# Strassen down-projection: exchange of the hidden-row sums and the row differences between the Pool and Vector engines

A Trainium2 kernel in raw Bass, reviewed for correctness before it was run.

## The reference

~~~python
import jax, jax.numpy as jnp
from jax import lax
import numpy as np
import math
D_MODEL = 1024
BATCH = 1
SEQ = 512
DEPTH = 1
MIX_WIDTH = D_MODEL
POOL_WIDTH = D_MODEL // 4
POOL_WINDOWS = (2, 4, 8, 16)
POOL_GROUP = POOL_WIDTH // len(POOL_WINDOWS)
HEAD_DIM = 64
ATTN_WIDTH = MIX_WIDTH - POOL_WIDTH
N_HEADS = ATTN_WIDTH // HEAD_DIM
DILATED_CONFIGS = ((128, 1), (512, 4), (2048, 16))
BLOCK = 128
ROPE_THETA = 10000.0
IN_WIDTH = POOL_WIDTH + 3 * ATTN_WIDTH
_FF_RAW = -(-8 * D_MODEL // 3)
D_FF = ((_FF_RAW + 255) // 256) * 256
EPS = 1e-6
def rms_norm(x, g):
    xf = x.astype(jnp.float32)
    y = xf * lax.rsqrt(jnp.mean(xf * xf, axis=-1, keepdims=True) + EPS)
    return (y * g.astype(jnp.float32)).astype(x.dtype)
def rope(x, pos):
    half = x.shape[-1] // 2
    freqs = ROPE_THETA ** (-jnp.arange(half, dtype=jnp.float32) * (2.0 / x.shape[-1]))
    ang = pos.astype(jnp.float32)[:, None] * freqs[None, :]
    cos = jnp.cos(ang)[None, :, None, :]
    sin = jnp.sin(ang)[None, :, None, :]
    xf = x.astype(jnp.float32)
    x1, x2 = xf[..., :half], xf[..., half:]
    out = jnp.concatenate([x1 * cos - x2 * sin, x2 * cos + x1 * sin], axis=-1)
    return out.astype(x.dtype)
def multi_scale_pool(u, w_pool, pool_scale):
    B, S, _ = u.shape
    ug = u.astype(jnp.float32).reshape(B, S, len(POOL_WINDOWS), POOL_GROUP)
    csum = lax.cumsum(ug, axis=1)
    t = jnp.arange(S)
    outs = []
    for gi, win in enumerate(POOL_WINDOWS):
        cg = csum[:, :, gi]
        shifted = jnp.pad(cg, ((0, 0), (win, 0), (0, 0)))[:, :S]
        cnt = jnp.minimum(t + 1, win).astype(jnp.float32)[None, :, None]
        outs.append((cg - shifted) / cnt - ug[:, :, gi])
    d = jnp.stack(outs, axis=2)
    y = jnp.einsum('bsgc,gcd->bsgd', d, w_pool.astype(jnp.float32))
    y = y.reshape(B, S, POOL_WIDTH) * pool_scale.astype(jnp.float32)
    return y.astype(u.dtype)
def dilated_branch(q, k, v, window, dilation):
    B, S, H, Dh = q.shape
    L = S // dilation
    nb = -(-L // BLOCK)
    Lp = nb * BLOCK
    w_sub = window // dilation
    def to_sub(a):
        a = a.reshape(B, L, dilation, H, Dh).transpose(0, 2, 1, 3, 4)
        return jnp.pad(a, ((0, 0), (0, 0), (0, Lp - L), (0, 0), (0, 0)))
    qs = to_sub(q).reshape(B, dilation, nb, BLOCK, H, Dh)
    kp = jnp.pad(to_sub(k), ((0, 0), (0, 0), (BLOCK, 0), (0, 0), (0, 0)))
    vp = jnp.pad(to_sub(v), ((0, 0), (0, 0), (BLOCK, 0), (0, 0), (0, 0)))
    def band(a):
        prev = a[:, :, :Lp].reshape(B, dilation, nb, BLOCK, H, Dh)
        cur = a[:, :, BLOCK:].reshape(B, dilation, nb, BLOCK, H, Dh)
        return jnp.concatenate([prev, cur], axis=3)
    kb, vb = band(kp), band(vp)
    scale = 1.0 / np.sqrt(Dh).astype(np.float32)
    s = jnp.einsum('brnqhd,brnkhd->brnhqk', qs.astype(jnp.float32), kb.astype(jnp.float32)) * scale
    qi = jnp.arange(BLOCK)[:, None]
    kj = jnp.arange(2 * BLOCK)[None, :]
    dist = qi + BLOCK - kj
    blk = jnp.arange(nb)[:, None, None]
    valid = (dist >= 0) & (dist <= w_sub) & (blk * BLOCK + kj - BLOCK >= 0)
    s = jnp.where(valid[None, None, :, None], s, -jnp.inf)
    m = jnp.max(s, axis=-1, keepdims=True)
    e = jnp.exp(s - m)
    den = jnp.sum(e, axis=-1, keepdims=True)
    lse = (m + jnp.log(den))[..., 0]
    o = jnp.einsum('brnhqk,brnkhd->brnqhd', e / den, vb.astype(jnp.float32))
    o = o.reshape(B, dilation, Lp, H, Dh)[:, :, :L].transpose(0, 2, 1, 3, 4).reshape(B, S, H, Dh)
    lse = lse.transpose(0, 1, 2, 4, 3).reshape(B, dilation, Lp, H)[:, :, :L]
    lse = lse.transpose(0, 2, 1, 3).reshape(B, S, H)
    return o, lse
def dilated_attention(q, k, v):
    outs, lses = [], []
    for window, dilation in DILATED_CONFIGS:
        o, lse = dilated_branch(q, k, v, window, dilation)
        outs.append(o)
        lses.append(lse)
    w = jax.nn.softmax(jnp.stack(lses, axis=0), axis=0)
    o = jnp.sum(w[..., None] * jnp.stack(outs, axis=0), axis=0)
    return o.astype(q.dtype)
def first_inputs(seed: int = 0) -> dict:
    key = jax.random.key(seed)
    ks = jax.random.split(key, 13)
    f32 = jnp.float32
    nrm = lambda k, shape, s: jax.random.normal(k, shape, f32) * s
    return {
        "x": jax.random.normal(ks[0], (BATCH, SEQ, D_MODEL), f32),
        "ln_pre_mix": 1.0 + nrm(ks[1], (DEPTH, D_MODEL), 0.05),
        "w_in": nrm(ks[2], (DEPTH, D_MODEL, IN_WIDTH), D_MODEL ** -0.5),
        "w_pool": nrm(ks[3], (DEPTH, len(POOL_WINDOWS), POOL_GROUP, POOL_GROUP), POOL_GROUP ** -0.5),
        "pool_scale": 1.0 + nrm(ks[4], (DEPTH, POOL_WIDTH), 0.1),
        "w_out": nrm(ks[5], (DEPTH, MIX_WIDTH, D_MODEL), MIX_WIDTH ** -0.5),
        "ln_post_mix": 1.0 + nrm(ks[6], (DEPTH, D_MODEL), 0.05),
        "ln_pre_ffn": 1.0 + nrm(ks[7], (DEPTH, D_MODEL), 0.05),
        "w_gate": nrm(ks[8], (DEPTH, D_MODEL, D_FF), D_MODEL ** -0.5),
        "w_up": nrm(ks[9], (DEPTH, D_MODEL, D_FF), D_MODEL ** -0.5),
        "w_down": nrm(ks[10], (DEPTH, D_FF, D_MODEL), D_FF ** -0.5),
        "ln_post_ffn": 1.0 + nrm(ks[11], (DEPTH, D_MODEL), 0.05),
    }
def first_block(x, ln_pre_mix, w_in, w_pool, pool_scale, w_out, ln_post_mix,
              ln_pre_ffn, w_gate, w_up, w_down, ln_post_ffn):
    B, S, _ = x.shape
    pos = jnp.arange(S)
    for l in range(DEPTH):
        h = rms_norm(x, ln_pre_mix[l])
        proj = h @ w_in[l]
        u_pool = proj[..., :POOL_WIDTH]
        q = proj[..., POOL_WIDTH:POOL_WIDTH + ATTN_WIDTH].reshape(B, S, N_HEADS, HEAD_DIM)
        k = proj[..., POOL_WIDTH + ATTN_WIDTH:POOL_WIDTH + 2 * ATTN_WIDTH].reshape(B, S, N_HEADS, HEAD_DIM)
        v = proj[..., POOL_WIDTH + 2 * ATTN_WIDTH:].reshape(B, S, N_HEADS, HEAD_DIM)
        q, k = rope(q, pos), rope(k, pos)
        pool_out = multi_scale_pool(u_pool, w_pool[l], pool_scale[l])
        attn_out = dilated_attention(q, k, v).reshape(B, S, ATTN_WIDTH)
        mix = jnp.concatenate([pool_out, attn_out], axis=-1) @ w_out[l]
        x = x + rms_norm(mix, ln_post_mix[l])
        h = rms_norm(x, ln_pre_ffn[l])
        f = (jax.nn.silu(h @ w_gate[l]) * (h @ w_up[l])) @ w_down[l]
        x = x + rms_norm(f, ln_post_ffn[l])
    return x
CHUNK = 64
Q_BLOCK = 128
H_DIFF = 4
H_FOX = 6
H_CHUNK = 6
N_PREV_CHUNKS = 8
REL_CLIP = 128
D_FF_2 = 2816
CONV_WIDTH = 3
PLE_DIM = 256
NEG_INF = -1e30
W_DIFF = H_DIFF * HEAD_DIM
W_FOX = H_FOX * HEAD_DIM
W_CHUNK = H_CHUNK * HEAD_DIM
MIX_WIDTH_2 = W_DIFF + W_FOX + W_CHUNK
IN_SIZES = (W_DIFF,) * 5 + (W_FOX,) * 3 + (H_FOX,) + (W_CHUNK,) * 3
IN_COLS = sum(IN_SIZES)
IN_SPLITS = tuple(int(c) for c in np.cumsum(IN_SIZES)[:-1])
ALIBI_SLOPES = tuple(2.0 ** (-8.0 * (h + 1) / H_DIFF) for h in range(H_DIFF))
def rms_norm_2(x, g):
    xf = x.astype(jnp.float32)
    y = xf * lax.rsqrt(jnp.mean(xf * xf, axis=-1, keepdims=True) + EPS)
    return (y * g.astype(jnp.float32)).astype(x.dtype)
def split_heads(t, n_heads):
    return t.reshape(t.shape[0], t.shape[1], n_heads, HEAD_DIM)
def query_blocks(q):
    b, s = q.shape[0], q.shape[1]
    q = q.reshape((b, s // Q_BLOCK, Q_BLOCK) + q.shape[2:])
    return jnp.swapaxes(q, 0, 1)
def merge_blocks(o):
    nb, b, qb, h, d = o.shape
    return jnp.swapaxes(o, 0, 1).reshape(b, nb * qb, h * d)
def diff_attention(q1, q2, k1, k2, v, lam, subln_g, lam_init):
    S = k1.shape[1]
    slopes = jnp.asarray(ALIBI_SLOPES, jnp.float32)
    kpos = jnp.arange(S)
    scale = HEAD_DIM ** -0.5
    def block(args):
        q1b, q2b, blk = args
        qpos = blk * Q_BLOCK + jnp.arange(Q_BLOCK)
        dist = jnp.abs(qpos[:, None] - kpos[None, :]).astype(jnp.float32)
        bias = -slopes[:, None, None] * dist
        allowed = (kpos[None, :] // CHUNK) <= (qpos[:, None] // CHUNK)
        def probs(qb, k):
            s = jnp.einsum('bqhd,bkhd->bhqk', qb, k).astype(jnp.float32) * scale + bias
            s = jnp.where(allowed, s, NEG_INF)
            return jax.nn.softmax(s, axis=-1)
        a = probs(q1b, k1) - lam * probs(q2b, k2)
        return jnp.einsum('bhqk,bkhd->bqhd', a.astype(v.dtype), v)
    nb = S // Q_BLOCK
    o = lax.map(block, (query_blocks(q1), query_blocks(q2), jnp.arange(nb)))
    o = rms_norm_2(o, subln_g) * (1.0 - lam_init)
    return merge_blocks(o)
def forgetting_attention(q, k, v, log_f):
    B, S, H, _ = q.shape
    F = jnp.cumsum(log_f, axis=1)
    F_k = jnp.transpose(F, (0, 2, 1))
    F_q = jnp.transpose(query_blocks(F), (0, 1, 3, 2))
    kpos = jnp.arange(S)
    scale = HEAD_DIM ** -0.5
    def block(args):
        qb, fq, blk = args
        qpos = blk * Q_BLOCK + jnp.arange(Q_BLOCK)
        s = jnp.einsum('bqhd,bkhd->bhqk', qb, k).astype(jnp.float32) * scale
        s = s + fq[..., None] - F_k[:, :, None, :]
        allowed = kpos[None, :] <= qpos[:, None]
        s = jnp.where(allowed, s, NEG_INF)
        pr = jax.nn.softmax(s, axis=-1)
        return jnp.einsum('bhqk,bkhd->bqhd', pr.astype(v.dtype), v)
    nb = S // Q_BLOCK
    o = lax.map(block, (query_blocks(q), F_q, jnp.arange(nb)))
    return merge_blocks(o)
def chunk_band(t):
    b, s, h, d = t.shape
    nc = s // CHUNK
    tc = t.reshape(b, nc, CHUNK, h, d)
    tp = jnp.pad(tc, ((0, 0), (N_PREV_CHUNKS, 0), (0, 0), (0, 0), (0, 0)))
    return jnp.concatenate([tp[:, j:j + nc] for j in range(N_PREV_CHUNKS + 1)], axis=2)
def chunk_attention(q, k, v, rel_table):
    B, S, H, d = q.shape
    nc = S // CHUNK
    band_len = (N_PREV_CHUNKS + 1) * CHUNK
    qc = q.reshape(B, nc, CHUNK, H, d)
    kb = chunk_band(k)
    vb = chunk_band(v)
    qq = np.arange(CHUNK)[:, None]
    kk = np.arange(band_len)[None, :]
    rel = N_PREV_CHUNKS * CHUNK + qq - kk
    idx = np.clip(rel, -REL_CLIP, REL_CLIP) + REL_CLIP
    bias = rel_table[:, idx].astype(jnp.float32)
    key_chunk = (jnp.arange(nc)[:, None] - N_PREV_CHUNKS
                 + (jnp.arange(band_len) // CHUNK)[None, :])
    valid = (key_chunk >= 0)[:, None, None, :]
    s = jnp.einsum('bcqhd,bckhd->bchqk', qc, kb).astype(jnp.float32) * (HEAD_DIM ** -0.5) + bias
    s = jnp.where(valid, s, NEG_INF)
    pr = jax.nn.softmax(s, axis=-1)
    o = jnp.einsum('bchqk,bckhd->bcqhd', pr.astype(v.dtype), vb)
    return o.reshape(B, S, H * d)
def conv_gated_mlp(h, w_up, conv_w, conv_b, w_down):
    u = h @ w_up
    S = u.shape[1]
    up = jnp.pad(u, ((0, 0), (CONV_WIDTH - 1, 0), (0, 0)))
    c = conv_b
    for j in range(CONV_WIDTH):
        c = c + conv_w[j] * up[:, j:j + S]
    gate, val = jnp.split(c, 2, axis=-1)
    return (jax.nn.silu(gate) * val) @ w_down
def second_inputs(seed: int = 0) -> dict:
    key = jax.random.key(seed)
    ks = jax.random.split(key, 20)
    f32 = jnp.float32
    nrm = lambda k, shape, s: jax.random.normal(k, shape, f32) * s
    gain = lambda k, shape: 1.0 + 0.05 * jax.random.normal(k, shape, f32)
    return {
        "x": jax.random.normal(ks[0], (BATCH, SEQ, D_MODEL), f32),
        "p": jax.random.normal(ks[1], (DEPTH, BATCH, SEQ, PLE_DIM), f32),
        "ln_mix": gain(ks[2], (DEPTH, D_MODEL)),
        "w_in": nrm(ks[3], (DEPTH, D_MODEL, IN_COLS), D_MODEL ** -0.5),
        "qk_gain": gain(ks[4], (DEPTH, 6, HEAD_DIM)),
        "lam_params": nrm(ks[5], (DEPTH, 4, HEAD_DIM), 0.1),
        "subln_gain": gain(ks[6], (DEPTH, HEAD_DIM)),
        "fgate_bias": jax.random.uniform(ks[7], (DEPTH, H_FOX), f32, 1.0, 4.0),
        "rel_bias": nrm(ks[8], (DEPTH, H_CHUNK, 2 * REL_CLIP + 1), 0.1),
        "w_out": nrm(ks[9], (DEPTH, MIX_WIDTH_2, D_MODEL), MIX_WIDTH_2 ** -0.5),
        "ln_ffn": gain(ks[10], (DEPTH, D_MODEL)),
        "w_up": nrm(ks[11], (DEPTH, D_MODEL, 2 * D_FF_2), D_MODEL ** -0.5),
        "conv_w": nrm(ks[12], (DEPTH, CONV_WIDTH, 2 * D_FF_2), CONV_WIDTH ** -0.5),
        "conv_b": nrm(ks[13], (DEPTH, 2 * D_FF_2), 0.02),
        "w_down": nrm(ks[14], (DEPTH, D_FF_2, D_MODEL), D_FF_2 ** -0.5),
        "ln_ple": gain(ks[15], (DEPTH, D_MODEL)),
        "w_ple_gate": nrm(ks[16], (DEPTH, D_MODEL, D_MODEL), D_MODEL ** -0.5),
        "w_ple_proj": nrm(ks[17], (DEPTH, PLE_DIM, D_MODEL), PLE_DIM ** -0.5),
    }
def second_block(x, p, ln_mix, w_in, qk_gain, lam_params, subln_gain, fgate_bias, rel_bias,
              w_out, ln_ffn, w_up, conv_w, conv_b, w_down, ln_ple, w_ple_gate, w_ple_proj):
    h = x
    for i in range(DEPTH):
        hn = rms_norm_2(h, ln_mix[i])
        z = hn @ w_in[i]
        (q1, q2, k1, k2, va, qf, kf, vf, fg, qc, kc, vc) = jnp.split(z, IN_SPLITS, axis=-1)
        g = qk_gain[i]
        q1 = rms_norm_2(split_heads(q1, H_DIFF), g[0])
        q2 = rms_norm_2(split_heads(q2, H_DIFF), g[0])
        k1 = rms_norm_2(split_heads(k1, H_DIFF), g[1])
        k2 = rms_norm_2(split_heads(k2, H_DIFF), g[1])
        va = split_heads(va, H_DIFF)
        lp = lam_params[i].astype(jnp.float32)
        lam_init = 0.8 - 0.6 * math.exp(-0.3 * i)
        lam = jnp.exp(jnp.sum(lp[0] * lp[1])) - jnp.exp(jnp.sum(lp[2] * lp[3])) + lam_init
        o_a = diff_attention(q1, q2, k1, k2, va, lam, subln_gain[i], lam_init)
        qf = rms_norm_2(split_heads(qf, H_FOX), g[2])
        kf = rms_norm_2(split_heads(kf, H_FOX), g[3])
        vf = split_heads(vf, H_FOX)
        log_f = jax.nn.log_sigmoid(fg.astype(jnp.float32) + fgate_bias[i].astype(jnp.float32))
        o_b = forgetting_attention(qf, kf, vf, log_f)
        qc = rms_norm_2(split_heads(qc, H_CHUNK), g[4])
        kc = rms_norm_2(split_heads(kc, H_CHUNK), g[5])
        vc = split_heads(vc, H_CHUNK)
        o_c = chunk_attention(qc, kc, vc, rel_bias[i])
        h = h + jnp.concatenate([o_a, o_b, o_c], axis=-1) @ w_out[i]
        h = h + conv_gated_mlp(rms_norm_2(h, ln_ffn[i]), w_up[i], conv_w[i], conv_b[i], w_down[i])
        gate = jax.nn.sigmoid(rms_norm_2(h, ln_ple[i]) @ w_ple_gate[i])
        h = h + (p[i] @ w_ple_proj[i]) * gate
    return h
def setup_inputs(seed=0):
    out = dict(first_inputs(seed))
    for name, value in second_inputs(seed + 1).items():
        if name != "x":
            out[name + "_2"] = value
    return out
def reference(
    x, ln_pre_mix, w_in, w_pool, pool_scale, w_out, ln_post_mix, ln_pre_ffn, w_gate, w_up,
    w_down, ln_post_ffn, p_2, ln_mix_2, w_in_2, qk_gain_2, lam_params_2, subln_gain_2,
    fgate_bias_2, rel_bias_2, w_out_2, ln_ffn_2, w_up_2, conv_w_2, conv_b_2, w_down_2, ln_ple_2,
    w_ple_gate_2, w_ple_proj_2,
):
    x = first_block(
        x, ln_pre_mix, w_in, w_pool, pool_scale, w_out, ln_post_mix, ln_pre_ffn, w_gate, w_up,
        w_down, ln_post_ffn,
    )
    return second_block(
        x, p_2, ln_mix_2, w_in_2, qk_gain_2, lam_params_2, subln_gain_2, fgate_bias_2,
        rel_bias_2, w_out_2, ln_ffn_2, w_up_2, conv_w_2, conv_b_2, w_down_2, ln_ple_2,
        w_ple_gate_2, w_ple_proj_2,
    )
_drawn_inputs = setup_inputs
def setup_inputs(seed=0):
    import zlib
    import numpy as np
    out = dict(_drawn_inputs(seed))
    spreads = {}
    factors = {'qk_gain_2': 3.888,
     'lam_params_2': 8.0,
     'subln_gain_2': 5.3,
     'rel_bias_2': 8.0,
     'conv_b_2': 6.306,
     'ln_ple_2': 38.568,
     'ln_ffn_2': 3.699}
    for name, (base, spread) in spreads.items():
        noise = np.random.default_rng([zlib.crc32(name.encode()), seed]).standard_normal(out[name].shape)
        drawn = base * np.exp(spread * noise) if base else spread * noise
        out[name] = __import__('jax').numpy.asarray(drawn.astype(out[name].dtype))
    for name, factor in factors.items():
        out[name] = (out[name] * factor).astype(out[name].dtype)
    return out
~~~

## The kernel before

This version passed the check below.

Parts that the change does not touch are left out, as marked.

~~~python
from contextlib import ExitStack
import numpy as np
import concourse.bass as bass
from concourse import mybir
P = 128
S = 512
T = S // P
D = 1024
KB = D // P
FF = 2816
MT = FF // P
HD = 64
EPS = 1e-6
ROOT = 1.0 / 32
CW = 256
RB = 2
CHUNK = KB * CW
QUARTER = CHUNK // 4
KIB = 1024
HALF = 256
BIG = 3.0e38
MASKED = -1.0e30
F32 = mybir.dt.float32
F32R = mybir.dt.float32r
ALU = mybir.AluOpType
ACT = mybir.ActivationFunctionType
AX = mybir.AxisListType.X
DIFF_Q1, DIFF_Q2, DIFF_K1, DIFF_K2, DIFF_V = (256 * i for i in range(5))
FOX = 1280
FOX_GATE = FOX + 3 * 384
CHK = FOX_GATE + 6
DIFF_SCALE = 1.0 - 0.2
LAM_INIT = 0.2
KH = KB // 2
PAIRS = 6
NPROB = 4
FALLING = (3, 2, 1, 0)
POOL_PARTS = 4
OUT_ORDER = ((1, 2, 0, 3), (1, 2, 3, 0))
ATTENDED = ("qkv", "d", "fox", "chk")
FIRST_TILES = ((0, 0), (0, 1), (1, 0), (1, 1), (0, 2), (0, 3), (1, 2), (1, 3))
SEVEN = 7
WHOLE = 3
N_MIXED = MT // 2 - WHOLE
LAST_TILES = ((0, 0), (1, 0), (0, 1), (1, 1), (0, 2), (0, 3), (1, 2), (1, 3))
TILE_END = (-2, 0, 3, 4)
STRASSEN = 9
STEPS = 2 * STRASSEN
PLAIN = MT // RB - STRASSEN
LEFT, RIGHT = slice(0, 512), slice(512, 1024)
BANKS = {"P1": (0, 2), "P2": (0, 2), "P6": (1, 3), "P3": (1, 3), "P5": (4, 6), "P7": (4, 6), "P4": (5, 7)}
W_QUARTER = {"P1": 0, "P5": 1, "P6": 2, "P4": 3, "P2": 0, "P3": 1, "P7": 2}
A_QUARTER = {"P1": 0, "P4": 1, "P6": 2, "P5": 3, "P2": 0, "P3": 1, "P7": 2}
W_LOW = {"P1": 1, "P5": 2, "P6": 3, "P4": 3, "P2": 1, "P3": 1, "P7": 2}
A_LOW = {"P1": 1, "P4": 1, "P5": 2, "P6": 2, "P2": 1, "P3": 2, "P7": 2}
W_PIECES = {"B11": (0, 1), "T1": (1, 2), "T2": (2, 3), "T4": (3, 4), "T24": (2, 4), "B2": (0, 2), "T3": (2, 3)}
# ... lines 57 to 74 left out
def weights_lo_at(d, i, k):
    shared = d and (i > 0 or k > 2)
    return 5 * STRASSEN * d + 3 * min(i, STRASSEN) + 2 * max(i - STRASSEN, 0) + k - shared
def rows_at(d, i, k):
    return 2 * STEPS * d + 2 * i + k
def raw_at(d, i):
# ... lines 81 to 110 left out
GATE_LOADS = 4
GATE_PIECES = [(c, t, 0, 512) for c in range(2) for t in range(T)][:-1] + [(1, T - 1, 0, 256), (1, T - 1, 256, 256)]
# ... lines 113 to 122 left out
SHIFTS = [{"act": {"S": 0.6, "out_rows": -1.98, "split": -0.42, ("split", "last"): -1.12,
# ... lines 124 to 160 left out
EARLY_LOAD = (1, 1)
class Slots:
    RANK = {kind: i for i, kind in enumerate((
# ... lines 164 to 325 left out
def two_blocks_kernel(nc, A, out):
# ... lines 327 to 331 left out
    N_OUT, N_UP = D // (RB * P), 2 * (MT // 2)
# ... lines 333 to 339 left out
    C_PP = C_DOWN2 + PLAIN
    C_GATE = C_PP + 1
    C_END = C_GATE + GATE_LOADS
# ... lines 343 to 350 left out
    G_PP = G_DOWN2 + T * PLAIN
    G_GATE = G_PP + T
# ... lines 353 to 444 left out
    with ExitStack() as ctx:
        def sb(name, shape, dt=F32):
            return ctx.enter_context(nc.sbuf_tensor(name, shape, dt))
        def sem(name):
            return ctx.enter_context(nc.semaphore(name))
# ... lines 450 to 480 left out
        ps = ctx.enter_context(nc.psum_tensor("ps", [P, 8, 512], F32))
# ... lines 482 to 502 left out
        w_sum = [at(f"w_sum{i}", kib, [P, KH, P]) for i, kib in enumerate((56, 58, 104, 106))]
        p1, p35, p5 = (at(name, kib, [P, 2, HALF]) for name, kib in (("p1", 88), ("p35", 90), ("p5", 92)))
        t_sums = [at(f"t_sum{i}", 20 + 4 * i, [P, KH, HALF]) for i in range(4)]
        t_hi = [at(f"t_hi{i}", kib, [P, KH, HALF], F32R) for i, kib in enumerate((60, 68, 76))]
        t_lo = [at(f"t_lo{i}", kib, [P, KH, HALF], F32R) for i, kib in enumerate((64, 72, 84))]
        t3_lo = at("t3_lo", 88, [P, KH, HALF], F32R)
        t4_hi = at("t4_hi", 98.5, [P, KH, HALF], F32R)
        t4_lo = [at(f"t4_lo{i}", kib, [P, KH // 2, HALF], F32R) for i, kib in enumerate((96, 106))]
        first_late_hi = at("first_late_hi", 36, [P, 2, KH, P], F32R)
        first_late_lo = at("first_late_lo", 40, [P, 2, KH, P], F32R)
        gate_p1, gate_p35, gate_p5 = (at(f"gate_p{n}", kib, [P, HALF]) for n, kib in ((1, 48), (35, 49), (5, 50)))
        t_sum_w = [at(f"t_sum_w{i}", kib, [P, 3, 512]) for i, kib in enumerate((60, 68))]
        first_two = at("first_two", 74, [P, 2, 512])
        first_copy = at("first_copy", 78, [P, 2, 512])
        row_diff = at("row_diff", 104, [P, 2, 2, HALF])
        mixT = at("mixT", 0, [P, KB, S])
        work = at("work", 16, [P, T, CW])
# ... lines 520 to 632 left out
        early_low = sem("early_low")
        raw_block = [sem("raw_block0"), sem("raw_block1")]
        w_sums = sem("w_sums")
        piece_hi = sem("piece_hi")
        piece_lo = sem("piece_lo")
        part_done = sem("part_done")
        sum_done = sem("sum_done")
        part_copied = sem("part_copied")
        late_gate_read = sem("late_gate_read")
        raw_gate = [sem("raw_gate0"), sem("raw_gate1")]
        raw_val = sem("raw_val")
        gate_w_sums = sem("gate_w_sums")
        gate_w_hi = sem("gate_w_hi")
        gate_w_lo = sem("gate_w_lo")
        val_w_hi = sem("val_w_hi")
        val_w_lo = sem("val_w_lo")
        gate_part = sem("gate_part")
        val_part = sem("val_part")
        gate_copied = sem("gate_copied")
        gate_sum = sem("gate_sum")
        gate_rest = sem("gate_rest")
        t_sum2 = sem("t_sum2")
        t_hi_done2 = sem("t_hi_done2")
        t_lo_done2 = sem("t_lo_done2")
        t_sum = sem("t_sum")
        down_raw = [sem("down_raw0"), sem("down_raw1")]
        down_sums = sem("down_sums")
        down_hi = sem("down_hi")
        down_lo = sem("down_lo")
        first_sums_lo = sem("first_sums_lo")
        rows_hi = sem("rows_hi")
        rows_lo = sem("rows_lo")
        row_sums = sem("row_sums")
        row_diffs = sem("row_diffs")
        down_part = sem("down_part")
        down_copied = sem("down_copied")
        down_summed = sem("down_summed")
        down_fixed = sem("down_fixed")
        t_hi_done = sem("t_hi_done")
        t_lo_done = sem("t_lo_done")
        N_CONST, N_HEADS = 11, 4
        EARLY_PARTS = len(columns(mixers[1].chunks[0]))
        def by_cols(slot):
            return [w[:, slot, :].rearrange("p (k n) -> p k n", k=KB) for w in (w_raw, w_hi, w_lo)]
        def by_rows(slot):
            return [w[:, slot, :].rearrange("p (k n) -> p k n", k=RB) for w in (w_raw, w_hi, w_lo)]
        def gate_weights(slot):
            return [w[:, slot, :].rearrange("p (k n) -> p k n", k=KH) for w in (w_raw, w_hi, w_lo)]
        def gate_bank(c, t, at_, wide):
            return ps[:, 0 if c and at_ else 4 * c + t, at_:at_ + wide]
        def gate_pieces(j, t):
            return [(i, at_, wide, G_GATE + T * j + t + (1 if at_ == 0 else 2))
                    for i, (c, t2, at_, wide) in enumerate(GATE_PIECES) if j == 2 * c + 1 and t == t2]
        N_BLOCK = N_UP - 4
        EARLY, LATE = C_UP1 % 2, 1 - C_UP1 % 2
        PLACE = {"S1": (EARLY, 0), "A11": (EARLY, 1), "A12": (EARLY, 2), "S4": (EARLY, 3), "S2": (LATE, 0), "S3": (LATE, 1)}
        TOK1, TOK2 = slice(0, HALF), slice(HALF, S)
        FIRST_LATE = ("S2", "A22")
        def first_late(name):
            n = FIRST_LATE.index(name)
            return first_late_hi[:, n, :, :], first_late_lo[:, n, :, :]
        def piece(w, name, e):
            slot, n = PLACE[name] if name != "A22" else (LATE, 2 + e)
            return w[:, slot, QUARTER * n:QUARTER * n + QUARTER].rearrange("p (k n) -> p k n", n=P)
        def block_of(name, e):
            m, half = int(name[1]) - 1, int(name[2]) - 1
            return by_cols((C_UP1 + e) % 2)[0][:, KH * half:KH * half + KH, P * m:P * m + P]
# ... lines 700 to 703 left out
        def turned_sum(n):
            if n < 4:
                return t_hi[n - 1][:, :, :], t_lo[n - 1][:, :, :]
            return tokens_of(h_hi, 0, TOK2), tokens_of(h_lo, 0, TOK2)
        GATE_PLACE = {"S1": 0, "S2": 0, "S3": 0, "A11": 1, "A12": 2, "S4": 3, "A22": 3}
        GATE_SLOT, VAL_SLOT = C_UP2 % 2, 1 - C_UP2 % 2
# ... lines 710 to 719 left out
        def gate_acc(name, e):
            return ps[:, {"A": 4 + e, "B": 6, "C": 7}[name], TOK1]
        def turned_sum2(n):
            return (t_hi[2][:, :, :], t3_lo[:, :, :]) if n == 3 else turned_sum(n)
# ... lines 724 to 729 left out
        def acc(name, e):
            return ps[:, {"A": 4, "B": 5, "C": 6}[name] - 4 * e, 0:HALF]
        def raw_blocks(j, e):
            return 8 * j + (16 - 8 * e)
        gate_row = ps[:, 7, :]
        late_gate = ps[:, 3, TOK2]
        early_gate = act_gate[:, 1, TOK1]
        def unsplit(half):
            return ps[:, 4 + half:8:2, :].rearrange("p t (k n) -> p t k n", n=P)
# ... lines 739 to 787 left out
        def row_quarters(st, i, first, end):
            return st[:, i % 2, :, :].rearrange("p k (h n) -> p (k h) n", n=HALF)[:, first:end, :]
        def rows_of_step(i):
            j = i % STRASSEN
            return hid[:, RB * j:RB * j + RB, :]
        def diagonal_rows(i):
            return rows_of_step(i).rearrange("p k (h n) -> p (k h) n", n=HALF)[:, 0:4:3, :]
        def kept(n):
            first = (0, 8)[n]
            return hid[:, first:first + 7:2, TOK2].rearrange("p (a h) n -> p a h n", h=2)
        def halves(row):
            return row.rearrange("p (h n) -> p h n", n=HALF)
        def bank_of(name, a):
            return ps[:, BANKS[name][a], :]
        block = ctx.enter_context(nc.Block())
        @block.sync
        def _(sp):
# ... lines 805 to 813 left out
            def down_loads(w, d, c0, slots_free):
                for i in range(STEPS):
                    src = rows(w)[i % STRASSEN]
                    if i < 2:
# ... lines 818 to 828 left out
                for n in range(PLAIN):
                    sp.wait_ge(down_sums, weight_sums_at(d, STEPS - PLAIN + n + 1, 0))
                    sp.wait_ge(down_lo, weights_lo_at(d, STEPS - PLAIN + n, 1))
                    load(c0 + n, (c0 + n) % 2, rows(w)[STRASSEN + n], rows=True)
            def out_chunks(w, c0, b):
# ... lines 834 to 921 left out
        def _(pool):
# ... lines 923 to 959 left out
            def mixer(mx):
                own_n, own_d = mx.cnt.of[mx.steps[0]]["N"], 0
                for s in mx.orders["pool"]:
# ... lines 963 to 987 left out
                    elif kind == "N":
                        u, kn = mx.unit[s[1:]], P * (s[2] + 1)
                        pool.wait_ge(rden_done, of["N"] + 1)
                        p = prob[:, u % NPROB, 0:kn]
                        pool.tensor_tensor(p, p, rden[:, u % 8:u % 8 + 1].to_broadcast([P, kn]), ALU.mult)\
                            .then_inc(normed, 1)
                    elif kind == "table":
# ... lines 995 to 1018 left out
                            lo, win = HD * s[2], 2 << (2 * m + s[2])
                            src = (spare, d)[s[2]]
                            pool.wait_ge(normed, own_n)
                            if own_d:
                                pool.wait_ge(pool_out, own_d)
                            pool.wait_ge(lo_done, lo_split[0])
                            link(pool.tensor_tensor(d[lo:lo + HD, 0:16], src[lo:lo + HD, 0:16],
                                                    pool_inv[lo:lo + HD, m, :], ALU.mult))
                            link(pool.tensor_scalar(d[lo:lo + HD, 16:S], src[lo:lo + HD, 16:S], 1.0 / win, None, ALU.mult))
                        else:
                            pool.tensor_tensor(d, d, u, ALU.subtract).then_inc(pool_out, 1)
            def gate_sums(j, first=False):
                s1, s2, s3, s4 = (gate_w_sum(n) for n in (1, 2, 3, 4))
                a11, a21, a12, a22 = (gate_block(name) for name in ("A11", "A21", "A12", "A22"))
                for half in range(2):
                    pool.wait_ge(raw_gate[half], 16 * j + 16)
                if not first:
                    pool.wait_ge(gate_w_lo, SEVEN * j)
                pool.tensor_tensor(s1, a21, a22, ALU.add).then_inc(gate_w_sums, 1)
                pool.wait_ge(gate_w_sums, 4 * j + 1)
                pool.tensor_tensor(s2, s1, a11, ALU.subtract).then_inc(gate_w_sums, 1)
                pool.wait_ge(gate_w_sums, 4 * j + 2)
                pool.tensor_tensor(s4, a12, s2, ALU.subtract).then_inc(gate_w_sums, 1)
                pool.wait_ge(gate_w_lo, SEVEN * j + 2)
                pool.tensor_tensor(s3, a11, a21, ALU.subtract).then_inc(gate_w_sums, 1)
            def down_sums_of(d, i):
                t, raw = t_sum_w[i % 2], down_raw_of(i)
                b11, b12, b21, b22 = raw[:, 0, LEFT], raw[:, 0, RIGHT], raw[:, 1, LEFT], raw[:, 1, RIGHT]
                pool.wait_ge(down_raw[down_slot(i)], raw_at(d, i))
                if i >= 2:
                    pool.wait_ge(down_lo, weights_lo_at(d, i - 1, 0))
                if i < STRASSEN:
                    pool.tensor_tensor(t[:, 0, :], b12, b11, ALU.subtract).then_inc(down_sums, 1)
                    pool.wait_ge(down_sums, weight_sums_at(d, i, 1))
                    pool.tensor_tensor(t[:, 1, :], b22, t[:, 0, :], ALU.subtract).then_inc(down_sums, 1)
                    pool.wait_ge(down_sums, weight_sums_at(d, i, 2))
                    pool.tensor_tensor(t[:, 2, :], t[:, 1, :], b21, ALU.subtract).then_inc(down_sums, 1)
                    return
                pool.tensor_tensor(t[:, 0, :], b22, b12, ALU.subtract).then_inc(down_sums, 1)
                pool.wait_ge(row_sums, STRASSEN * d + i - STRASSEN + 1)
                if i >= STRASSEN + 2:
                    pool.wait_ge(rows_lo, rows_at(d, i - 2, 2))
                rows = rows_of_step(i)
                pool.tensor_tensor(row_diff[:, i % 2, :, :], halves(rows[:, 1, :]), rows[:, 0:1, TOK1].to_broadcast([P, 2, HALF]),
                                   ALU.subtract).then_inc(row_diffs, 1)
            def first_sums_low(name, count):
                pool.wait_ge(down_hi, weights_hi_at(1, 0, count))
                return pool.tensor_tensor(down_piece(w_lo, 0, name), down_source(0, name),
                                          down_piece(w_hi, 0, name).bitcast(F32), ALU.subtract)
            def block_sums(j, e, first=False):
                s1, s2, s3, s4 = (s[:, :, :] for s in w_sum)
                a11, a21, a12, a22 = (block_of(name, e) for name in ("A11", "A21", "A12", "A22"))
                def of_load(ins):
                    return ins.then_inc(w_sums, 1)
                pool.wait_ge(raw_block[e], raw_blocks(j, e))
                if not first:
                    pool.wait_ge(piece_lo, round_done(j - 1, 2))
                elif j:
                    pool.wait_ge(piece_lo, 1)
                of_load(pool.tensor_tensor(s1, a21, a22, ALU.add))
                if not first or j:
                    pool.wait_ge(piece_lo, round_done(j, 1))
                pool.wait_ge(w_sums, 4 * j + 1)
                of_load(pool.tensor_tensor(s2, s1, a11, ALU.subtract))
                if not first:
                    pool.wait_ge(piece_lo, round_done(j - 1, 6))
                elif j:
                    pool.wait_ge(piece_lo, 4)
                pool.wait_ge(w_sums, 4 * j + 2)
                of_load(pool.tensor_tensor(s4, a12, s2, ALU.subtract))
                if not first or j:
                    pool.wait_ge(piece_lo, round_done(j, 4))
                of_load(pool.tensor_tensor(s3, a11, a21, ALU.subtract))
            for t in range(T):
                pool.wait_ge(x_squared, t + 1)
                rstd(x_rs[:, t:t + 1], x_ss[:, t:t + 1]).then_inc(x_rstd, 1)
            link(pool.memset(nid[:, :].bitcast(F32), 0.0))
            for row in (0, 32):
# ... lines 1097 to 1123 left out
            pool.wait_ge(part_done, parts_done(N_BLOCK - 1, 1))
            for i in range(1, STEPS):
                down_sums_of(0, i)
                if 3 <= i < 3 + EARLY_PARTS:
# ... lines 1128 to 1165 left out
            pool.wait_ge(gate_part, SEVEN * (N_MIXED - 1) + 5)
            for i in range(1, STEPS):
                down_sums_of(1, i)
                if i == 2:
# ... lines 1170 to 1173 left out
        def _(act):
# ... lines 1175 to 1339 left out
            def rows_high(d, i, k):
                first, end = ((0, 2), (2, 4))[k] if i < STRASSEN else ((0, 1), (1, 3))[k]
                if k == 0:
                    act.wait_ge(hid_done, MT * d + RB * (i % STRASSEN) + RB)
                    src = diagonal_rows(i) if i < STRASSEN else rows_of_step(i)[:, 1:2, TOK1]
                elif i < STRASSEN:
                    act.wait_ge(row_sums, STRASSEN * d + i + 1)
                    src = halves(rows_of_step(i)[:, 0, :])
                else:
                    act.wait_ge(row_diffs, STRASSEN * d + i - STRASSEN + 1)
                    src = row_diff[:, i % 2, :, :]
                if i >= 2:
                    act.wait_ge(down_part, quarters_free(d, i, A_QUARTER, range(first, end)))
                act.activation(row_quarters(st_hi, i, first, end), src, ACT.Copy).then_inc(rows_hi, 1)
            def first_copied(d):
                act.wait_ge(down_part, part_at(d, STRASSEN - 1, "P1"))
# ... lines 1356 to 1499 left out
            def conv_swiglu(c0, g0, hid0):
# ... lines 1501 to 1555 left out
                def mixed_pair(q, e, first=False, last=False):
                    i = q + WHOLE
                    if not first:
                        act.wait_ge(gate_part, SEVEN * q)
                        act.activation(ps[:, 1, TOK1], gate_acc("A", 1 - e), ACT.Copy).then_inc(gate_rest, 1)
                        act.wait_ge(gate_w_sums, 4 * q + 3)
                        hi("S4")
# ... lines 1563 to 1626 left out
                act.wait_ge(gate_part, SEVEN * q + 7)
                act.activation(ps[:, 1, TOK1], gate_acc("A", 1), ACT.Copy).then_inc(gate_rest, 1)
                second_tap(q, q + WHOLE)
                down_high(1, 0, "T2")
# ... lines 1631 to 1698 left out
        def _(dve):
# ... lines 1700 to 1769 left out
            def rows_of_projection(mx, s):
# ... lines 1771 to 1776 left out
                if kind == "qkv":
# ... lines 1778 to 1784 left out
                    half = HD // 2
                    dve.tensor_tensor(w, src, rope_cos[:, t:t + 1, :].to_broadcast([P, 4, HD]), ALU.mult)
                    dve.tensor_tensor(sw[:, :, 0:half], src[:, :, half:HD],
                                      rope_sin[:, t:t + 1, 0:half].to_broadcast([P, 4, half]), ALU.mult)
                    link(dve.tensor_tensor(sw[:, :, half:HD], src[:, :, 0:half],
                                           rope_sin[:, t:t + 1, half:HD].to_broadcast([P, 4, half]), ALU.mult))
                    dve.tensor_tensor(w, w, sw, ALU.add)
                elif kind == "dv":
                    dve.tensor_copy(va[:, t, :], bank[:, 0:CW]).then_inc(bank_read, 1)
                    return
                else:
# ... lines 1796 to 1799 left out
                    ins = dve.tensor_tensor(heads_of(work[:, t, :]), heads_of(bank[:, 0:CW]),
                                            qk_rs[:, r % 4, :].rearrange("p (h o) -> p h o", o=1)
                                            .to_broadcast([P, 4, HD]), ALU.mult)
                    if kind == "d":
                        ins.then_inc(bank_read, 1)
# ... lines 1805 to 1825 left out
            def combine(mx, pair):
# ... lines 1827 to 1833 left out
                dve.tensor_tensor(od[:, pair, :, :].rearrange("p t (h d) -> p (t h) d", d=HD), bank,
                                  rs_c[:, :].rearrange("p (n o) -> p n o", o=1).to_broadcast([P, 2 * T, HD]), ALU.mult)\
                    .then_inc(shared_read, 1)
            def biased_scores(mx, m, t):
# ... lines 1838 to 1943 left out
            def last_rows(src, j, c0, st0, stage, d=None):
# ... lines 1945 to 1955 left out
                    split_lo(c0 + 1, (c0 + 1) % 2, t)
                if d is not None:
                    add_kept(d, "P3", 1)
                dve.wait_ge(st_hi_done, st0 + 2)
                dve.tensor_tensor(st_lo[:, 1, :, P:S], source_rows(src, j + 1)[:, :, P:S],
                                  st_hi[:, 1, :, P:S].bitcast(F32), ALU.subtract).then_inc(st_lo_done, 1)
                if d is not None:
                    dve.wait_ge(down_part, part_at(d, STEPS - 1, "P7"))
                    for a in range(2):
                        seven = halves(bank_of("P7", a))
                        dve.tensor_tensor(halves(bank_of("P4", a)), seven, kept(0)[:, a], ALU.add)
                        dve.tensor_tensor(seven, seven, kept(1)[:, a], ALU.add).then_inc(down_fixed, 1)
            def add_kept(d, name, a):
                dve.wait_ge(down_part, part_at(d, STEPS - 1, name))
                bank = halves(bank_of(name, a))
                dve.tensor_tensor(bank, bank, kept(0)[:, a], ALU.add).then_inc(down_fixed, 1)
            def down_low(d, i, name):
                dve.wait_ge(down_hi, weights_hi_at(d, i, {"B11": 1, "T1": 2, "T24": 4, "B2": 1, "T3": 2}[name]))
                dve.tensor_tensor(down_piece(w_lo, i, name), down_source(i, name), down_piece(w_hi, i, name).bitcast(F32),
                                  ALU.subtract).then_inc(down_lo, 1)
            def rows_low(d, i, k):
                first, end = ((0, 2), (2, 4))[k] if i < STRASSEN else ((0, 1), (1, 3))[k]
                if k == 0:
                    src = diagonal_rows(i) if i < STRASSEN else rows_of_step(i)[:, 1:2, TOK1]
                else:
                    src = halves(rows_of_step(i)[:, 0, :]) if i < STRASSEN else row_diff[:, i % 2, :, :]
                dve.wait_ge(rows_hi, rows_at(d, i, k + 1))
                dve.tensor_tensor(row_quarters(st_lo, i, first, end), src, row_quarters(st_hi, i, first, end).bitcast(F32),
                                  ALU.subtract).then_inc(rows_lo, 1)
            def rows_summed(d, i):
                early, late = rows_of_step(i)[:, 0, TOK1], rows_of_step(i)[:, 0, TOK2]
                link(dve.tensor_tensor(late, late, rows_of_step(i)[:, 1, TOK2], ALU.add))
                dve.tensor_tensor(early, late, early, ALU.subtract).then_inc(row_sums, 1)
            def down_steps(d, start):
                for i in range(start, STRASSEN):
                    down_low(d, i, "B11")
                    rows_low(d, i, 0)
                    rows_summed(d, i)
                    down_low(d, i, "T1")
                    rows_low(d, i, 1)
                    down_low(d, i, "T24")
                for i in range(STRASSEN, STEPS):
                    down_low(d, i, "B2")
                    if i == STRASSEN + 1:
                        dve.wait_ge(down_part, part_at(d, STRASSEN - 1, "P6"))
                        dve.wait_ge(down_copied, 2 * d + 2)
                        for a in range(2):
                            dve.tensor_tensor(first_two[:, a, :], bank_of("P6", a), first_copy[:, a, :], ALU.add)\
                                .then_inc(down_summed, 1)
                        for a in range(2):
                            dve.wait_ge(down_summed, 4 * d + 1 + a)
                            dve.tensor_tensor(kept(0)[:, a], halves(bank_of("P5", a)), halves(first_two[:, a, :]), ALU.add)\
                                .then_inc(down_summed, 1)
                    rows_low(d, i, 0)
                    down_low(d, i, "T3")
                    rows_low(d, i, 1)
                    if i == STRASSEN + 2:
                        dve.wait_ge(down_part, part_at(d, STRASSEN - 1, "P4"))
                        for a in range(2):
                            dve.tensor_tensor(kept(1)[:, a], halves(first_two[:, a, :]), halves(bank_of("P4", a)), ALU.subtract)
            def block_swiglu():
                def lo(name, e, count):
                    dve.wait_ge(piece_hi, count)
                    dve.tensor_tensor(piece(w_lo, name, e), piece_source(name, e), piece(w_hi, name, e).bitcast(F32),
                                      ALU.subtract).then_inc(piece_lo, 1)
                def turned_lo(n):
                    hi, low = turned_sum(n)
                    dve.wait_ge(t_hi_done, n)
                    dve.tensor_tensor(low, t_sums[n - 1][:, :, :], hi.bitcast(F32), ALU.subtract).then_inc(t_lo_done, 1)
                def token_sum(n):
                    dst = by_tiles(t_sums[n - 1][:, :, :])
                    if n == 2:
                        dve.wait_ge(t_sum, 1)
                        dve.tensor_tensor(dst, unsplit(1), by_tiles(t_sums[0][:, :, :]), ALU.subtract).then_inc(t_sum, 1)
                        return
                    if n == 4:
                        dve.wait_ge(t_sum, 2)
                        hi, lo = (tokens_of(h, 1, TOK1).bitcast(F32) for h in (h_hi, h_lo))
                        link(dve.tensor_tensor(t_sums[3][:, :, :], hi, t_sums[1][:, :, :], ALU.subtract))
                        dve.tensor_tensor(t_sums[3][:, :, :], t_sums[3][:, :, :], lo, ALU.add).then_inc(t_sum, 1)
                        return
                    hi, lo = (tokens_of(h, 0, (TOK1, TOK2)[n // 2]).bitcast(F32) for h in (h_hi, h_lo))
                    link(dve.tensor_tensor(dst, unsplit(n // 2), by_tiles(hi), ALU.subtract))
                    dve.tensor_tensor(t_sums[n - 1][:, :, :], t_sums[n - 1][:, :, :], lo, ALU.subtract).then_inc(t_sum, 1)
# ... lines 2040 to 2043 left out
                def begin():
# ... lines 2045 to 2068 left out
                    dve.wait_ge(part_copied, copies_made(0, 2))
                    dve.tensor_tensor(gate_row[:, TOK1], p1[:, 0, :], acc("C", 0), ALU.add).then_inc(sum_done, 1)
                    lo("A11", 1, 8)
                    lo("S3", 0, 9)
# ... lines 2073 to 2076 left out
                def period(p, e, last=False, first=False):
                    dve.wait_ge(part_done, parts_done(p, 1))
                    dve.wait_ge(part_copied, copies_made(p, 3))
                    dve.tensor_tensor(sums_to(p, e, 0, TOK2), acc("A", e), p35[:, e, :], ALU.add).then_inc(sum_done, 1)
                    if first:
                        lo("A22", 1, 12)
# ... lines 2083 to 2100 left out
                    if e:
                        dve.wait_ge(hid_done, p + 4)
                    dve.tensor_tensor(sums_to(p + 1, 1 - e, 0, TOK1), p1[:, 1 - e, :], acc("C", 1 - e), ALU.add)\
                        .then_inc(sum_done, 1)
                    if e:
# ... lines 2106 to 2116 left out
                def second_rows(p, e):
                    dve.wait_ge(part_done, parts_done(p, 4))
                    dve.wait_ge(part_copied, copies_made(p, 1))
                    dve.tensor_tensor(sums_to(p, e, 1, TOK2), acc("A", e), p5[:, e, :], ALU.add).then_inc(sum_done, 1)
                def gated(p):
                    row = hid_row(p + 3, slice(0, S))
# ... lines 2123 to 2125 left out
                def late_gated(p):
                    row = hid_row(p + 4, TOK2)
                    dve.wait_ge(sum_done, sums_read(p, 2))
                    dve.wait_ge(gate_silu, p + 5)
                    return dve.tensor_tensor(row, row, late_gate, ALU.mult)
                def last_gated(p, e):
                    dve.wait_ge(part_done, parts_done(p, 7))
                    dve.tensor_tensor(hid_row(p + 4, TOK1), acc("A", e), early_gate, ALU.mult)\
                        .then_inc(hid_done, 1)
                begin()
# ... lines 2136 to 2138 left out
                rows_low(0, 0, 0)
                rows_summed(0, 0)
                period(N_BLOCK - 2, 0, last=True)
                p = N_BLOCK - 1
                dve.wait_ge(part_done, parts_done(p, 1))
                dve.wait_ge(part_copied, copies_made(p, 3))
                dve.tensor_tensor(hid_row(p + 3, TOK2), acc("A", 1), p35[:, 1, :], ALU.add).then_inc(sum_done, 1)
                gated(p)
                down_low(0, 1, "B11")
                rows_low(0, 1, 0)
                dve.wait_ge(part_done, parts_done(p, 2))
                dve.tensor_tensor(hid_row(p + 4, TOK2), acc("A", 1), p5[:, 1, :], ALU.add).then_inc(sum_done, 1)
                late_gated(p).then_inc(late_gate_read, 1)
                rows_summed(0, 1)
                down_low(0, 1, "T1")
                dve.wait_ge(part_done, parts_done(p, 3))
                dve.tensor_tensor(hid_row(p + 4, TOK1), acc("A", 1), early_gate, ALU.mult).then_inc(hid_done, 1)
                rows_low(0, 1, 1)
                down_low(0, 1, "T24")
            def conv_swiglu(c0, g0):
# ... lines 2159 to 2196 left out
                def token_sum(n):
                    t = t_sums[n - 1][:, :, :]
                    b11, b12, b21, b22 = ([tokens_of(h, half, tok).bitcast(F32) for h in (h_hi, h_lo)]
                                          for half, tok in ((0, TOK1), (0, TOK2), (1, TOK1), (1, TOK2)))
                    more, less = ((b12, b11), (b22, [t_sums[0][:, :, :]]), (b22, b12), (b21, [t_sums[1][:, :, :]]))[n - 1]
                    dve.wait_ge(h_lo_done, 4 * T)
# ... lines 2203 to 2210 left out
                def whole_pair(i):
# ... lines 2212 to 2231 left out
                    for m in range(2):
# ... lines 2233 to 2235 left out
                        if i == WHOLE - 1 and m == 0:
                            rows_low(1, 0, 0)
                            rows_summed(1, 0)
                    if i == 1:
                        turned_lo(2)
# ... lines 2241 to 2245 left out
                def mixed_pair(q, e, first=False, last=False):
# ... lines 2247 to 2255 left out
                    else:
                        gate_taps(i - 1, 1, 6 * i - 2)
                    add(ps[:, 0, TOK1], "C", e, gate_p1, SEVEN * q + 3, 3 * q + 2, 2 * i - 1)
                    if first:
                        lo("A22", gate_pieces_done(q, 2))
                    else:
                        gated_value(i - 1, 1, 6 * i - 1, between=("A22", gate_pieces_done(q, 2)))
                    add(ps[:, 0, TOK2], "A", e, gate_p35, SEVEN * q + 5, 3 * q + 3, 2 * i - 1)
                    lo("S3", gate_pieces_done(q, 3))
                    gate_taps(i, 0, 6 * i + 1)
                    if first:
                        turned_lo(4)
                    gated_value(i, 0, 6 * i + 2)
                    add(ps[:, 1, TOK2], "A", e, gate_p5, SEVEN * q + 6, 3 * q + 1, 2 * i)
                    if last:
                        down_low(1, 0, "B11")
# ... lines 2272 to 2359 left out
        def _(pe):
# ... lines 2361 to 2387 left out
            def by_semaphore(name):
                return {"biased": biased, "pt_lo": pt_lo_done, "pt_hi": pt_hi_done, "shared": shared_read}[name]
            def own_bank(mx, s):
                if mx.returned[s]:
                    sem_, value = mx.returned[s]
                    pe.wait_ge(by_semaphore(sem_), value)
# ... lines 2394 to 2434 left out
            def mixer(mx):
                for s in mx.orders["pe"]:
# ... lines 2437 to 2485 left out
                    elif kind == "out":
# ... lines 2487 to 2489 left out
                        def ready(k, half):
# ... lines 2491 to 2494 left out
                            elif j == 0 and k == 0:
                                name, count = mx.bank_last[2 * t + half]
                                pe.wait_ge(by_semaphore(name), count)
# ... lines 2498 to 2568 left out
                    elif kind == "PVd":
# ... lines 2570 to 2579 left out
                        mm.then_inc(shared_filled, 1)
            def row_tile(t, rows_hi, rows_lo, slot, first, last, ready=None, by_halves=False):
                _, hi, lo = by_rows(slot)
                tok = slice(P * t, P * t + P)
# ... lines 2584 to 2613 left out
            def down_part_of(d, i, name):
                pe.wait_ge(rows_lo, rows_at(d, i, A_LOW[name]))
                if (d, i) == (1, 0) and W_LOW[name] == 3:
                    pe.wait_ge(first_sums_lo, 1)
# ... lines 2618 to 2642 left out
            def up_products(c0, b, gate_read, gate0, hid0, small_turns=None):
# ... lines 2644 to 2677 left out
                for i in range(1, 2 if b == 1 else WHOLE):
                    pair(i)
            def part(bank, name, e, rows_hi, rows_lo, first, count, weights=None):
                pe.wait_ge(piece_lo, count)
                hi, lo = weights or (piece(w_hi, name, e), piece(w_lo, name, e))
# ... lines 2683 to 2710 left out
            def block_products():
# ... lines 2712 to 2722 left out
                part(acc("A", 1), "S2", 1, *turned_sum(2), False, round_done(N_BLOCK, 1))
            def gate_part_of(name, e, bank, rows_hi, rows_lo, first, count):
                pe.wait_ge(gate_w_lo, count)
                hi, lo = gate_piece(w_hi, name), gate_piece(w_lo, name)
# ... lines 2727 to 2827 left out
_INS = ['x', 'ln_pre_mix', 'w_in', 'w_pool', 'pool_scale', 'w_out', 'ln_post_mix', 'ln_pre_ffn', 'w_gate',
# ... lines 2829 to 2853 left out
def kernel(**inputs):
# ... lines 2855 to 2863 left out
    for name, a in given.items():
        arrays[f"in_{name}_dram"] = a
        A[name] = nc.dram_tensor(f"in_{name}_dram", a.shape, mybir.dt.from_np(a.dtype), kind="ExternalInput").ap()
    out = nc.dram_tensor("out_0_dram", (1, S, D), F32, kind="ExternalOutput").ap()
# ... lines 2868 to 2871 left out
~~~

## The change

The change rebalances the elementwise work of the two Strassen down projections. Most of the in-place hidden-row sums of the first nine steps move from the Vector engine into Pool's `down_sums_of`, slotted between the first and second weight sums. The row differences of the last nine steps move from Pool to the Vector engine as `rows_subtracted`, issued one step ahead into the two `row_diff` slots. A new semaphore `row_first` orders Pool's two dependent row operations.

~~~diff
--- before.py
+++ after.py
@@ -662,8 +662,9 @@
         first_sums_lo = sem("first_sums_lo")
         rows_hi = sem("rows_hi")
         rows_lo = sem("rows_lo")
         row_sums = sem("row_sums")
+        row_first = sem("row_first")
         row_diffs = sem("row_diffs")
         down_part = sem("down_part")
         down_copied = sem("down_copied")
         down_summed = sem("down_summed")
@@ -1048,20 +1049,20 @@
                 if i >= 2:
                     pool.wait_ge(down_lo, weights_lo_at(d, i - 1, 0))
                 if i < STRASSEN:
                     pool.tensor_tensor(t[:, 0, :], b12, b11, ALU.subtract).then_inc(down_sums, 1)
+                    if i >= 2 - d:
+                        pool.wait_ge(rows_lo, rows_at(d, i, 1))
+                        rows = rows_of_step(i)
+                        pool.tensor_tensor(rows[:, 0, TOK2], rows[:, 0, TOK2], rows[:, 1, TOK2], ALU.add).then_inc(row_first, 1)
+                        pool.wait_ge(row_first, (STRASSEN - 2) * d + i - 1 + d)
+                        pool.tensor_tensor(rows[:, 0, TOK1], rows[:, 0, TOK2], rows[:, 0, TOK1], ALU.subtract).then_inc(row_sums, 1)
                     pool.wait_ge(down_sums, weight_sums_at(d, i, 1))
                     pool.tensor_tensor(t[:, 1, :], b22, t[:, 0, :], ALU.subtract).then_inc(down_sums, 1)
                     pool.wait_ge(down_sums, weight_sums_at(d, i, 2))
                     pool.tensor_tensor(t[:, 2, :], t[:, 1, :], b21, ALU.subtract).then_inc(down_sums, 1)
                     return
                 pool.tensor_tensor(t[:, 0, :], b22, b12, ALU.subtract).then_inc(down_sums, 1)
-                pool.wait_ge(row_sums, STRASSEN * d + i - STRASSEN + 1)
-                if i >= STRASSEN + 2:
-                    pool.wait_ge(rows_lo, rows_at(d, i - 2, 2))
-                rows = rows_of_step(i)
-                pool.tensor_tensor(row_diff[:, i % 2, :, :], halves(rows[:, 1, :]), rows[:, 0:1, TOK1].to_broadcast([P, 2, HALF]),
-                                   ALU.subtract).then_inc(row_diffs, 1)
             def first_sums_low(name, count):
                 pool.wait_ge(down_hi, weights_hi_at(1, 0, count))
                 return pool.tensor_tensor(down_piece(w_lo, 0, name), down_source(0, name),
                                           down_piece(w_hi, 0, name).bitcast(F32), ALU.subtract)
@@ -1985,18 +1986,28 @@
             def rows_summed(d, i):
                 early, late = rows_of_step(i)[:, 0, TOK1], rows_of_step(i)[:, 0, TOK2]
                 link(dve.tensor_tensor(late, late, rows_of_step(i)[:, 1, TOK2], ALU.add))
                 dve.tensor_tensor(early, late, early, ALU.subtract).then_inc(row_sums, 1)
+            def rows_subtracted(d, i):
+                rows = rows_of_step(i)
+                if i >= STRASSEN + 2:
+                    dve.wait_ge(rows_hi, rows_at(d, i - 2, 2))
+                dve.tensor_tensor(row_diff[:, i % 2, :, :], halves(rows[:, 1, :]), rows[:, 0:1, TOK1].to_broadcast([P, 2, HALF]),
+                                  ALU.subtract).then_inc(row_diffs, 1)
             def down_steps(d, start):
                 for i in range(start, STRASSEN):
                     down_low(d, i, "B11")
                     rows_low(d, i, 0)
-                    rows_summed(d, i)
                     down_low(d, i, "T1")
                     rows_low(d, i, 1)
                     down_low(d, i, "T24")
                 for i in range(STRASSEN, STEPS):
+                    if i == STRASSEN:
+                        dve.wait_ge(row_sums, STRASSEN * d + STRASSEN)
+                        rows_subtracted(d, i)
                     down_low(d, i, "B2")
+                    if i + 1 < STEPS:
+                        rows_subtracted(d, i + 1)
                     if i == STRASSEN + 1:
                         dve.wait_ge(down_part, part_at(d, STRASSEN - 1, "P6"))
                         dve.wait_ge(down_copied, 2 * d + 2)
                         for a in range(2):
~~~

## The check

The check is the build for the chip, then a run in the instruction-level simulator with its race detector on. The run must end, and the outputs must be finite and agree with the reference within bounds. The ways it can end:

A. it passes
B. a data race: two accesses to the same memory (SBUF, PSUM or DRAM) that nothing orders, a PSUM bank conflict among them
C. a semaphore race: a wait that different increments can meet, or an increment or clear that is not ordered with a wait and can change what the wait sees
D. deadlock or hang: instructions wait on each other for ever, whether the build finds the cycle, the simulator stops, or the run times out
E. NaN or inf turns up in an output or on the way
F. wrong values: finite, but they differ from the reference by more than the check allows
G. a read of memory that was never written or still holds another tile's data, or an access out of bounds
H. the build refuses the kernel: no space, an operand or instruction that the hardware rules do not allow, or a check of the builder such as low-precision accumulation
I. the chip stops the program with an error

## The review, before the run

**Row sums on Pool: accesses.** The two operations overwrite `rows[:, 0, TOK2]` and then `rows[:, 0, TOK1]`. Earlier readers are `rows_high(d, i, 0)` on ScalarE and `rows_low(d, i, 0)` on VectorE, both over `diagonal_rows`. Pool waits `rows_lo >= rows_at(d, i, 1)`, the increment of exactly that `rows_low`. That instruction itself waited for `rows_hi`, and ScalarE waited `hid_done` before that. So the WAR hazards and the RAW on `hid` are closed.

Later readers are closed too. ScalarE waits `row_sums`, and VectorE's `rows_low(d, i, 1)` waits `rows_hi` behind ScalarE. Pool's own RAW on TOK2 is held by `row_first`.

**Counts.**
- `row_first`: d=0 runs i=2..8, and the wait is i-1, giving 1..7. d=1 runs i=1..8, and the wait is 7+i, giving 8..15. These are exact.
- `row_sums`: VectorE gives (0,0), (0,1) and (1,0); Pool gives 7 and 8. The total is 18, as before. This relies on hidden calls `down_steps(0, 2)` and `down_steps(1, 1)`, which the `2 - d` guard and the formulas match.
- `row_diffs`: step 9 on entry plus 10..17 gives nine per projection, in order.

**Two engines incrementing `row_sums`.**
- Pool's third increment needs `rows_lo` 5, which VectorE issues after `rows_summed(0, 1)`.
- VectorE's (1,0) increment follows its wait for 9.
- Pool's (1,1) increment needs `rows_lo` 39, issued after `rows_summed(1, 0)`.
- Pool cannot reach sum i+1 before ScalarE has passed its wait for sum i, because `rows_low(i, 1)` lies between.

**`row_diff` slots.** Slot `i % 2` is rewritten by step i+2. `rows_subtracted` waits `rows_hi >= rows_at(d, i - 2, 2)`, which covers ScalarE's read. VectorE's own read, `rows_low(i-2, 1)`, is one iteration earlier in program order. Same-engine WAR without a wait already occurs in `last_rows` on `seven`. VectorE's later read of its own write goes through ScalarE's `rows_hi`.

Bytes 104 to 108 KiB also hold `w_sum[2..3]` and `t4_lo[1]`. Pool's old accesses reach VectorE through `row_sums`. PE's reads reach it through `down_part`, ScalarE and `rows_hi`, well before step 9.

**`kept(0)` and `kept(1)`.** These write row 0's TOK2 at steps 10 and 11, after the wait for all nine sums. `rows_subtracted` reads only row 1 and row 0's TOK1, so there is no overlap.

**Deadlock.** Pool step i issues `t[:, 0]`, then waits for `rows_low(i, 0)`, then issues the other weight sums. VectorE reaches `rows_low(i, 0)` after step i-1 and B11 of step i. ScalarE's `rows_high(i, 0)` needs only `hid_done` and PE parts of step i-2. T1 needs `t[:, 0]`, which is already issued. A cycle needs ScalarE to run T2 of step i ahead of `rows_high(i, 0)`. Its loop is hidden, but VectorE's order is B11, rows 0, T1, rows 1, T24.

In the late steps, the wait for `row_sums` is already implied by `rows_low(8, 1)`. The `rows_hi` wait for step i+1 is already implied by `rows_low(i-1, 1)`.

**Least trusted place: Pool's second-projection tail.** PE's P4 and P6 of (1,0) wait `first_sums_lo`. If Pool produced it in the hidden `if i == 2:` body, the new wait would close a loop. Pool (1,2) would need `rows_low(1, 2, 0)`, then `rows_high`, then P4 of (1,0), then `first_sums_lo`.

The code argues against that. `down_sums_of(1, 2)` overwrites `t_sum_w[0]`, the buffer step 0's T2 and T4 sums were written to. Its wait, `weights_lo_at(1, 1, 0)` = 47, covers only B11 and T1 of (1,0). Since the earlier version passed, `first_sums_low` must precede step 2 in Pool's program.

**Removed Pool waits.** At step 17 Pool still waits `down_lo` through step 15. It loses only one `rows_low` of knowledge, and later users had to wait for steps 16 and 17 anyway.

**Numerics and legality.** Operations and operand order are unchanged and in fp32. All operands are in SBUF with full partitions. VectorE already uses the same broadcast form. There is one extra semaphore.

Chances: A 80, B 4, C 3, D 9, E 0, F 2, G 0, H 2, I 0.
Forecast: A

## The result

The version failed with a data race.

~~~text
RaceCondition: Single-core race (core 0)
WRITE(row_diff_97) without proper synchronization with prior op READ(row_diff_97) which is DVE instruction #702, but this WRITE is only synchronized with DVE instructions through #697.
Prior Instruction I-5764 : DVE TensorTensor wait:S[rows_hi]>=20 out=[dt.float32r@st_lo_51_set+1280:[[2048, 128], [1, 512]]] in=[dt.float32@row_diff_97_set+512:[[1024, 128], [1, 512]], dt.float32@st_hi_50_set+1280:[[2048, 128], [1, 512]]] op=AluOpType.subtract  update:S[rows_lo]++1
Current Instruction I-5768 : DVE TensorTensor wait:S[rows_hi]>=20 out=[dt.float32@row_diff_97_set+512:[[1024, 128], [1, 512]]] in=[dt.float32@hid_49_set+2560:[[11264, 128], [1, 512]], dt.float32@hid_49_set+2048:[[11264, 128], [0, 2], [1, 256]]] op=AluOpType.subtract  update:S[row_diffs]++1
~~~

## The repair

A later version passed the same check. Against the failing version:

~~~diff
--- before.py
+++ after.py
@@ -1984,19 +1984,19 @@
                 dve.tensor_tensor(row_quarters(st_lo, i, first, end), src, row_quarters(st_hi, i, first, end).bitcast(F32),
                                   ALU.subtract).then_inc(rows_lo, 1)
             def rows_summed(d, i):
                 early, late = rows_of_step(i)[:, 0, TOK1], rows_of_step(i)[:, 0, TOK2]
                 link(dve.tensor_tensor(late, late, rows_of_step(i)[:, 1, TOK2], ALU.add))
                 dve.tensor_tensor(early, late, early, ALU.subtract).then_inc(row_sums, 1)
             def rows_subtracted(d, i):
                 rows = rows_of_step(i)
                 if i >= STRASSEN + 2:
-                    dve.wait_ge(rows_hi, rows_at(d, i - 2, 2))
+                    dve.wait_ge(rows_lo, rows_at(d, i - 2, 2))
                 dve.tensor_tensor(row_diff[:, i % 2, :, :], halves(rows[:, 1, :]), rows[:, 0:1, TOK1].to_broadcast([P, 2, HALF]),
                                   ALU.subtract).then_inc(row_diffs, 1)
             def down_steps(d, start):
                 for i in range(start, STRASSEN):
                     down_low(d, i, "B11")
                     rows_low(d, i, 0)
                     down_low(d, i, "T1")
                     rows_low(d, i, 1)
                     down_low(d, i, "T24")
~~~

## Why

**The fault.** `rows_subtracted` writes `row_diff[:, i % 2, :, :]`. That slot was last used by step i-2, where two engines read it: ScalarE in `rows_high(d, i - 2, 1)` and VectorE itself in `rows_low(d, i - 2, 1)`. The change guards the write with `dve.wait_ge(rows_hi, rows_at(d, i - 2, 2))`. `rows_hi` is incremented by ScalarE's read, so of the two reads this wait covers only ScalarE's. Nothing but program order puts VectorE's own read before the write.

**Matching the message.** The tool shows `S[rows_hi]>=20` on both instructions. `rows_at(0, 9, 2)` is 0 + 18 + 2 = 20.
- The prior instruction is `rows_low(0, 9, 1)`. It reads `row_diff` slot 1 (offset 512) and increments `rows_lo`.
- The current one is `rows_subtracted(0, 11)`. Step 11 uses rows 4 and 5 of `hid`, at offsets 2048 and 2560, as printed, and slot 11 % 2 = 1.

**Program order on VectorE.** Trip 9 of the second loop issues, in order:
- `rows_subtracted(0, 9)`
- `down_low(0, 9, "B2")`
- `rows_subtracted(0, 10)`
- `rows_low(0, 9, 0)`
- `down_low(0, 9, "T3")`
- `rows_low(0, 9, 1)`

Trip 10 then issues `down_low(0, 10, "B2")` and `rows_subtracted(0, 11)`. Counting back from #702 as `rows_low(0, 9, 1)`, #697 is `rows_subtracted(0, 9)`, if only tensor instructions are numbered.

That fits the rest of the message. `rows_hi` reaches 20 by `rows_high(0, 9, 1)`, which itself waited for `row_diffs` to reach 1. That increment belongs to `rows_subtracted(0, 9)`. The chain through ScalarE therefore proves VectorE complete only up to that instruction, and the read at #702 is later. The wait for 20 was also already met before #702 could start, so repeating it says nothing about #702.

**How the change introduced it.** While the write was on Pool, its guard was `pool.wait_ge(rows_lo, rows_at(d, i - 2, 2))`. That waited for VectorE's read and, through it, for ScalarE's. The move to VectorE replaced `rows_lo` by `rows_hi` and dropped the wait for VectorE's read.

**The repair.** One line changes: the wait becomes `dve.wait_ge(rows_lo, rows_at(d, i - 2, 2))`. In the printed code only `rows_low` increments `rows_lo`, twice per step. Its 20th increment is `rows_low(0, 9, 1)`, since steps 0 to 8 give 18 and step 9 gives 19 and 20.

The wait now proves that the slot's last VectorE reader is complete. It still covers ScalarE, because that reader waited for `rows_hi` 20. The awaited increment is always earlier in VectorE's own program (trip i-2, while the write is issued in trip i-1), so it cannot deadlock on itself. This adds the missing order rather than hiding the accesses.

Everything else in the change stays, and the repaired version passed. That includes the row sums on Pool, `row_first`, and the one-step-ahead issue.

**Not settled.** `last_rows` reads `seven` and overwrites it in the next VectorE instruction with no printed wait, and that passed. `seven` is in PSUM, and the writing instruction also reads `seven` itself. The evidence does not show which rule of the checker separates the two cases.

## On a chip

Harm on a chip is not shown. The VectorE page of the Trainium skill ("VectorE: DVE Perf Modes") measures stale data for a same-engine read after an unwaited write, and says one intervening VectorE operation removes it. This case is a write after a read with `down_low(0, 10, "B2")` between, so it may be only the checker that objects, though the page gives no measurement for that order.

## The review in hindsight

The review reached the exact place, under "`row_diff` slots", and closed it wrongly. The step was: "VectorE's own read, `rows_low(i-2, 1)`, is one iteration earlier in program order. Same-engine WAR without a wait already occurs in `last_rows` on `seven`." It took one accepted pair as showing that program order was enough here. That pair is an in-place update in PSUM, while this one rewrites an SBUF slot from other sources.

The code gave contrary signs. The removed Pool line waited on `rows_lo`, and the new line waits on `rows_hi`. The kernel also often orders one engine against itself: `link(...)` in `rows_summed`, `dve.wait_ge(down_summed, 4 * d + 1 + a)`, and the new `row_first`. Those are weaker signs: they guard reads after writes, and the body of `link` is not printed.

The review also wrote that the `rows_hi` wait "is already implied by `rows_low(i-1, 1)`". That showed the wait added nothing beyond what the reader itself had waited for, so it could not prove that reader complete.

The counts of `row_first`, `row_sums` and `row_diffs`, the Pool accesses and the absence of a deadlock were judged in line with the repaired version's pass. The place named as least trusted was elsewhere, in Pool's tail, and B was given 4.

## What to carry to other kernels

When work moves to another engine, list the last readers of every buffer it overwrites again, and check that some wait proves each of them complete, including readers on the new engine itself. A wait that the earlier reader also had to pass proves nothing about that reader; look for a wait on the count that the increment of the reader itself, or of a later compute instruction on its engine, brings, or for an explicit drain. If the move changes which semaphore guards a reused slot, work out which reads the old one covered and the new one does not. One unguarded same-engine pair that the checker accepts does not license another with different operands.
